# A change to a kernel

A Trainium2 kernel in Tile. Each change is traced through the code before it is run; then its result is given, and at the end why.

## The inputs

From the reference program:

~~~python
D_MODEL = 1024
BATCH = 1
SEQ = 1024
DEPTH = 1
PLE_DIM = 256
A_WIDTH = D_MODEL // 4
A_DK = 64
A_DV = 64
A_HEADS = A_WIDTH // A_DV
A_CHUNK = 16
B_WIDTH = D_MODEL // 4
B_CH = 64
B_GROUPS = B_WIDTH // B_CH
B_CHUNK = 128
C_WIDTH = D_MODEL // 2
C_NOPE = 64
C_ROPE = 32
C_V = 64
C_HEADS = C_WIDTH // C_V
C_Q_RANK = 384
C_KV_RANK = 256
Q_BLOCK = 128
ROPE_THETA = 10000.0
MIX_WIDTH = A_WIDTH + B_WIDTH + C_WIDTH
IN_SIZES = (A_WIDTH, A_WIDTH, A_WIDTH, A_WIDTH, B_WIDTH, B_WIDTH, C_Q_RANK, C_KV_RANK, C_ROPE)
IN_COLS = sum(IN_SIZES)
IN_SPLITS = tuple(int(s) for s in np.cumsum(IN_SIZES)[:-1])
D_FF = int(math.ceil(8 * D_MODEL / 3 / 256)) * 256
LN_EPS = 1e-5
RMS_EPS = 1e-6
DEEPNORM_ALPHA = (2 * DEPTH) ** 0.25
DEEPNORM_BETA = (8 * DEPTH) ** -0.25
kernel_name = "hybrid_hgrn2_sgu_mla_deepnorm"
_first_inputs = setup_inputs
_narrow_inputs = setup_inputs
~~~

The reference program's inputs, by name, type and shape:

~~~text
x: float32 [1, 1024, 1024]
p: float32 [1, 1, 1024, 256]
positions: int32 [1, 1024]
ln_in_g: float32 [1024]
ln_in_b: float32 [1024]
w_in: float32 [1, 1024, 2208]
hgrn_lb_logits: float32 [1, 256]
hgrn_norm_g: float32 [1, 256]
sgu_ln_g: float32 [1, 256]
sgu_ln_b: float32 [1, 256]
sgu_w_s: float32 [1, 4, 128, 128]
sgu_b_s: float32 [1, 4, 128]
mla_q_norm_g: float32 [1, 384]
mla_w_uq: float32 [1, 384, 768]
mla_kv_norm_g: float32 [1, 256]
mla_w_ukv: float32 [1, 256, 1024]
w_out: float32 [1, 1024, 1024]
ln1_g: float32 [1, 1024]
ln1_b: float32 [1, 1024]
w_gate_up: float32 [1, 1024, 5632]
w_down: float32 [1, 2816, 1024]
ple_w_gate: float32 [1, 1024, 1024]
ple_w_proj: float32 [1, 256, 1024]
ln2_g: float32 [1, 1024]
ln2_b: float32 [1, 1024]
~~~

## The kernel

This version passes the check below. Parts that the changes do not touch are left out, as marked.

~~~python
import math
from contextlib import ExitStack
import numpy as np
import concourse.bass as bass
import concourse.tile as tile
from concourse import mybir
F32 = mybir.dt.float32
F32R = mybir.dt.float32r
BF16 = mybir.dt.bfloat16
I32 = mybir.dt.int32
AF = mybir.ActivationFunctionType
ALU = mybir.AluOpType
AX = mybir.AxisListType
P = 128
S = 1024
D = 1024
NT = S // P
NK = D // P
FF = 2816
NF = FF // P
LN_EPS = 1e-5
RMS_EPS = 1e-6
ALPHA = 2.0 ** 0.25
QSCALE = 96.0 ** -0.5
NEG = -1e30
LEVELS = (1, 2, 4, 8, 16, 32, 64)
PARTS = ((0, 3), (3, 6), (6, 9), (9, 12), (12, 15), (15, 18), (18, 22))
INV2PI = 1.0 / (2.0 * math.pi)
PIECES = []
_rest = INV2PI
for _i in range(5):
    _step = 2.0 ** (-14 - 12 * _i)
    _c = round(_rest / _step) * _step
    PIECES.append(_c)
    _rest -= _c
MAG1 = 1.5 * 2.0 ** 35
MAG2 = 1.5 * 2.0 ** 23
def build(tc, A, out):
    nc = tc.nc
    ctx = ExitStack()
    with ctx:
        cp = ctx.enter_context(tc.tile_pool(name="cp", bufs=1))
        mp = ctx.enter_context(tc.tile_pool(name="mp", bufs=1))
        pp = ctx.enter_context(tc.tile_pool(name="pp", bufs=1, space=bass.MemoryType.PSUM))
        dp = ctx.enter_context(tc.tile_pool(name="dp", bufs=1, space=bass.MemoryType.DRAM))
        uid = [0]
        def nm(s):
            uid[0] += 1
            return f"{s}_{uid[0]}"
        def pg(shape=(P, 1024), dt=F32, n="pg"):
            return mp.tile(list(shape), dt, tag="pg", name=nm(n), bufs=8)
        def big(shape, dt=F32, n="big"):
            return mp.tile(list(shape), dt, tag="big", name=nm(n), bufs=4)
        def hslot(shape, dt=F32R, n="hs"):
            return mp.tile(list(shape), dt, tag="hs", name=nm(n), bufs=4)
        def smt(tag, bufs):
            def f(shape, dt=F32, n=tag):
                return mp.tile(list(shape), dt, tag=tag, name=nm(n), bufs=bufs)
            return f
        sm = smt("smM", 2)
        smX = smt("smX", 1)
        smS = smt("smS", 4)
        smH = smt("smH", 3)
        def ld(shape, dt=F32, n="ld"):
            return mp.tile(list(shape), dt, tag="ld", name=nm(n), bufs=2)
        def ti(tag, w=8, bufs=4):
            return mp.tile([P, w], F32, tag="ti" + tag, name=nm("ti" + tag), bufs=bufs)
        def psu(n="u"):
            return pp.tile([P, 1024], F32, tag="u", name=nm(n), bufs=2)
        def psb(n="b"):
            return pp.tile([P, 512], F32, tag="b", name=nm(n), bufs=2)
        def psc(n="c"):
            return pp.tile([P, 512], F32, tag="c", name=nm(n), bufs=1)
        def psd(n="d"):
            return pp.tile([P, 512], F32, tag="d", name=nm(n), bufs=1)
        def dram(shape, n):
            return dp.tile(list(shape), F32, name=nm(n))
        mm = nc.tensor.matmul
        act = nc.scalar.activation
        V = nc.vector
        G = nc.gpsimd
        dma = nc.sync.dma_start
        def sub_lo(eng, lo, src, hi):
            eng.tensor_tensor(out=lo, in0=src, in1=hi, op=ALU.subtract)
        npage = [0]
        def wpage(src, w=1024, gain=None):
            raw = mp.tile([P, 1024], F32, tag="raw", name=nm("raw"), bufs=3)
            dma(out=raw[:, :w], in_=src)
            hi = mp.tile([P, 1024], F32R, tag="W", name=nm("whi"), bufs=10)
            lo = mp.tile([P, 1024], F32R, tag="W", name=nm("wlo"), bufs=10)
            npage[0] += 1
            if gain is None:
                nc.scalar.copy(out=hi[:, :w], in_=raw[:, :w])
                sub_lo(G if npage[0] % 4 == 0 else V, lo[:, :w], raw[:, :w], hi[:, :w])
            else:
                act(out=hi[:, :w], in_=raw[:, :w], func=AF.Copy, scale=gain)
                V.scalar_tensor_tensor(out=lo[:, :w], in0=raw[:, :w], scalar=gain, in1=hi[:, :w],
                                       op0=ALU.mult, op1=ALU.subtract)
            return hi, lo
        def const(name, shape, dt=F32):
            t = cp.tile(list(shape), dt, name=nm(name))
            dma(out=t, in_=A[name])
            return t
        mhalf = cp.tile([P, 8], F32, name="mhalf")
        G.memset(mhalf, -0.5)
        def rstd_of(r, var, eps, mul=1.0):
            G.tensor_scalar(out=r, in0=var, scalar1=mul, scalar2=eps, op0=ALU.mult, op1=ALU.add)
            G.tensor_tensor(out=r, in0=r, in1=mhalf[:, :r.shape[1]], op=ALU.pow)
        def ln_stats(src, width, tag):
            k = width // min(width, 512)
            w = width // k
            st = mp.tile([P, k, 6], F32, tag="bn" + tag, name=nm("bnst"), bufs=1)
            for i in range(k):
                V.bn_stats(out=st[:, i, :], in_=src[:, i * w:(i + 1) * w])
            t = ti(tag)
            V.bn_aggr(out=t[:, 0:2], in_=st)
            rstd_of(t[:, 2:3], t[:, 1:2], LN_EPS)
            return t
        def ln_apply(dst, src, t, g, b, eng=None):
            if eng is not None:
                V.scalar_tensor_tensor(out=t[:, 3:4], in0=t[:, 0:1], scalar=-1.0, in1=t[:, 2:3],
                                       op0=ALU.mult, op1=ALU.mult)
                act(out=dst, in_=src, func=AF.Identity, scale=t[:, 2:3], bias=t[:, 3:4])
                V.tensor_tensor(out=dst, in0=dst, in1=g, op=ALU.mult)
                eng.tensor_tensor(out=dst, in0=dst, in1=b, op=ALU.add)
                return
            V.scalar_tensor_tensor(out=dst, in0=src, scalar=t[:, 0:1], in1=g, op0=ALU.subtract, op1=ALU.mult)
            V.scalar_tensor_tensor(out=dst, in0=dst, scalar=t[:, 2:3], in1=b, op0=ALU.mult, op1=ALU.add)
        def to_hT(src, t, hThi, hTlo):
            ps = psu("hT")
            for k in range(NK):
                nc.tensor.transpose(out=ps[:, k * P:(k + 1) * P], in_=src[:, k * P:(k + 1) * P], identity=ident)
            v = ps.rearrange("p (k n) -> p k n", k=NK)
            c = (t % 4) * P
            dh = hThi[t // 4][:, :, c:c + P]
            nc.scalar.copy(out=dh, in_=v)
            V.tensor_tensor(out=hTlo[t // 4][:, :, c:c + P], in0=v, in1=dh, op=ALU.subtract)
        def new_hT():
            hi = [hslot([P, NK, 512], n="hThi") for _ in range(2)]
            lo = [hslot([P, NK, 512], n="hTlo") for _ in range(2)]
            return hi, lo
        h_d = [dram([P, D], "h_d") for _ in range(NT)]
        pl_d = [dram([P, D], "pl_d") for _ in range(NT)]
        v_d = [dram([P, 2, 256], "v_d") for _ in range(NT // 2)]
        g_d = [dram([P, 2, 256], "g_d") for _ in range(NT // 2)]
        cn_d = [dram([P, 672], "cn_d") for _ in range(NT)]
        mix_d = [dram([4, P, NK, P], "mix_d") for _ in range(2)]
        qn_d = [dram([P, 2, S], "qn_d") for _ in range(4)]
        qr_d = [dram([P, 2, S], "qr_d") for _ in range(2)]
        kn_d = [dram([P, 2, S], "kn_d") for _ in range(4)]
        kr_d = dram([32, 2, S], "kr_d")
        pT = []
        wp = []
        def ple_pair(k):
            hl = big([P, 2, S], F32R, n="pT")
            for pairs, name, hi, lo, eng in ((pT, "pT", hl[:, 0, :], hl[:, 1, :], V),
                                             (wp, "w_pp", pg(dt=F32R, n="wph"), pg(dt=F32R, n="wpl"), G)):
                raw = mp.tile([P, 1024], F32, tag="raw", name=nm("raw"), bufs=3)
                dma(out=raw, in_=A[name][k])
                nc.scalar.copy(out=hi, in_=raw)
                sub_lo(eng, lo, raw, hi)
                pairs.append((hi, lo))
        def x_load(t):
            xt = pg(n="x")
            dma(out=xt, in_=A["x"][t])
            return xt
        xts = [x_load(0)]
        ple_pair(0)
        ple_pair(1)
        lnin = big([P, 2, D], n="lnin")
        dma(out=lnin[:, 0, :], in_=A["lnin"][0:1, :].partition_broadcast(P))
        dma(out=lnin[:, 1, :], in_=A["lnin"][1:2, :].partition_broadcast(P))
        ident = const("ident", [P, P])
        xts.append(x_load(1))
        hThi, hTlo = new_hT()
        def ple(t, hf):
            ps = (psc, psd)[hf]("ple")
            c = slice(hf * 512, hf * 512 + 512)
            tc_ = slice(t * P, (t + 1) * P)
            for k in range(2):
                mm(ps, pT[k][0][:, tc_], wp[k][0][:, c], start=(k == 0), stop=False)
                mm(ps, pT[k][0][:, tc_], wp[k][1][:, c], start=False, stop=False)
                mm(ps, pT[k][1][:, tc_], wp[k][0][:, c], start=False, stop=(k == 1))
            o = smH([P, 512], n="plo")
            nc.scalar.copy(out=o, in_=ps)
            dma(out=pl_d[t][:, c], in_=o)
        def w_in_T(i):
            return wpage(A["w_inT"][i])
        def nat_mm(ps, t, pages, width):
            n = 0
            for (hi, lo, ks) in pages:
                for j, k in enumerate(ks):
                    th = hThi[t // 4][:, k, (t % 4) * P:(t % 4 + 1) * P]
                    tl = hTlo[t // 4][:, k, (t % 4) * P:(t % 4 + 1) * P]
                    wh = hi[:, j * width:(j + 1) * width]
                    wl = lo[:, j * width:(j + 1) * width]
                    mm(ps, th, wh, start=(k == 0), stop=False)
                    mm(ps, th, wl, start=False, stop=False)
                    mm(ps, tl, wh, start=False, stop=(k == NK - 1))
# ... lines 200 to 210 left out
        def x_tile(t):
            xt = xts[t] if t < len(xts) else x_load(t)
            mv = ln_stats(xt, D, "l")
            ln_apply(xt, xt, mv, lnin[:, 0, :], lnin[:, 1, :], V)
            dma(out=h_d[t], in_=xt)
            to_hT(xt, t, hThi, hTlo)
        ai_pages = nat_pages("w_ai", 512, 2)
        norm_g = cp.tile([P, 256], F32, name="norm_g")
        dma(out=norm_g, in_=A["rows256"][0:1, 2, :].partition_broadcast(P))
# ... lines 220 to 232 left out
        dma(out=cmaskf, in_=A["cmask"])
        cmask = cp.tile([P, P], BF16, name="cmask")
        V.tensor_copy(out=cmask, in_=cmaskf)
        identb = cp.tile([P, P], BF16, name="identb")
        V.tensor_copy(out=identb, in_=ident)
        lbt = cp.tile([P, 8], F32, name="lbt")
        dma(out=lbt[:, 0:2], in_=A["lbl"])
        V.tensor_tensor(out=lbt[:, 2:4], in0=lbt[:, 0:2], in1=lbt[:, 0:2], op=ALU.subtract)
        act(out=lbt[:, 2:4], in_=lbt[:, 2:4], func=AF.Exp)
        V.reciprocal(out=lbt[:, 4:6], in_=lbt[:, 2:4])
        V.tensor_tensor(out=lbt[:, 4:6], in0=lbt[:, 4:6], in1=lbt[:, 2:4], op=ALU.mult)
        V.tensor_tensor(out=lbt[:, 6:8], in0=lbt[:, 4:6], in1=lbt[:, 4:6], op=ALU.subtract)
        V.tensor_scalar(out=lbt[:, 2:4], in0=lbt[:, 6:8], scalar1=-1.0, scalar2=1.0, op0=ALU.mult, op1=ALU.add)
        pos_i = const("pos", [P, NT], I32)
        invf = cp.tile([P, 16], F32, name="invf")
        dma(out=invf, in_=A["invf"][0:1, :].partition_broadcast(P))
        posf = cp.tile([P, NT], F32, name="posf")
        V.tensor_copy(out=posf, in_=pos_i)
        NP_ = len(PIECES)
# ... lines 252 to 255 left out
        V.tensor_tensor(out=ang.rearrange("p (t f) -> p t f", f=16),
                        in0=posf[:, :, None].to_broadcast([P, NT, 16]),
                        in1=invf[:, None, :].to_broadcast([P, NT, 16]), op=ALU.mult)
        angr = trg[:, 128:256].bitcast(F32R)
        V.tensor_copy(out=angr, in_=ang)
        V.tensor_tensor(out=ang, in0=ang, in1=angr, op=ALU.subtract)
        U = big([P, 2 * NP_, P], n="U")
# ... lines 263 to 270 left out
        V.tensor_reduce(out=turn, in_=U.rearrange("p i n -> p n i"), axis=AX.X, op=ALU.add)
        tr = trg[:, 384:512]
        V.tensor_scalar(out=tr, in0=turn, scalar1=MAG2, scalar2=MAG2, op0=ALU.add, op1=ALU.subtract)
        V.tensor_tensor(out=turn, in0=turn, in1=tr, op=ALU.subtract)
        V.tensor_scalar(out=turn, in0=turn, scalar1=2.0 * math.pi, scalar2=3.1415925, op0=ALU.mult, op1=ALU.min)
        V.tensor_scalar(out=turn, in0=turn, scalar1=-3.1415925, scalar2=None, op0=ALU.max)
        V.scalar_tensor_tensor(out=tr, in0=turn, scalar=-1.0, in1=turn, op0=ALU.mult, op1=ALU.max)
        V.tensor_scalar(out=tr, in0=tr, scalar1=-1.0, scalar2=math.pi / 2, op0=ALU.mult, op1=ALU.add)
        t3 = turn.rearrange("p (t f) -> p t f", f=16)
        c3 = tr.rearrange("p (t f) -> p t f", f=16)
        c4 = c3[:, :, None, :].to_broadcast([P, NT, 4, 16])
        t4 = t3[:, :, None, :].to_broadcast([P, NT, 4, 16])
# ... lines 283 to 286 left out
        CS = []
        for nmx, src in (("C", C4), ("S", S4)):
# ... lines 289 to 295 left out
        CT, ST = CS
        def T_mm(pss, page):
            hi, lo = page
            for k in range(NK):
                wh = hi[:, k * P:(k + 1) * P]
                wl = lo[:, k * P:(k + 1) * P]
                for hf in range(2):
                    mm(pss[hf], wh, hThi[hf][:, k, :], start=(k == 0), stop=False)
                    mm(pss[hf], wh, hTlo[hf][:, k, :], start=False, stop=False)
                for hf in range(2):
                    mm(pss[hf], wl, hThi[hf][:, k, :], start=False, stop=(k == NK - 1))
# ... lines 307 to 335 left out
        dma(out=mski, in_=A["lmask"])
        masks = cp.tile([P, 64 * len(LEVELS)], mybir.dt.uint8, name="masks")
        V.tensor_copy(out=masks, in_=mski)
# ... lines 339 to 350 left out
        HF = S // 2
        for hf in range(2):
# ... lines 353 to 356 left out
        T = [[Fg[g][:, hf * HF:(hf + 1) * HF] for hf in range(2)] for g in range(2)]
        Tl = [pg(n="Tl") for _ in range(2)]
        Toff = 0
        for li, l in enumerate(LEVELS):
# ... lines 361 to 387 left out
            Toff += n
        def put_mix(src, t, nt, k0, psf, smf):
            w = nt * 256
            ps = psf("mx")
            for j in range(2 * nt):
                nc.tensor.transpose(out=ps[:, j * P:(j + 1) * P], in_=src[:, j * P:(j + 1) * P], identity=ident)
            m = smf([P, 512], n="m")
            nc.scalar.copy(out=m[:, :w], in_=ps[:, :w])
            for j in range(nt):
                dma(out=mix_d[t // 4][t % 4 + j, :, k0:k0 + 2, :],
                    in_=m[:, j * 256:(j + 1) * 256].rearrange("p (k n) -> p k n", k=2))
# ... lines 399 to 437 left out
        dma(out=wsT, in_=A["wsT"])
        sgu_g = sgp[:, 512:768]
        sgu_b = sgp[:, 768:1024]
        dma(out=sgu_g, in_=A["rows256"][0:1, 0, :].partition_broadcast(P))
        dma(out=sgu_b, in_=A["rows256"][0:1, 1, :].partition_broadcast(P))
        triu = sm([P, P], n="triu")
        dma(out=triu, in_=A["triu"])
        G.tensor_tensor(out=wsT, in0=wsT, in1=triu[:, None, :].to_broadcast([P, 4, P]), op=ALU.mult)
# ... lines 446 to 507 left out
        V.tensor_scalar(out=gq, in0=gq, scalar1=QSCALE, scalar2=None, op0=ALU.mult)
# ... lines 509 to 512 left out
        dma(out=perm, in_=A["perm"])
# ... lines 514 to 532 left out
        def cq_of(a, k, c):
            return cqT[k][:, a, c]
        def ck_of(a, k, c):
            return ckT[:, a, k, c]
        def lat_T(pss, pages, col, cT, nk):
            for k in range(nk):
                hi, lo = pages[k]
# ... lines 540 to 547 left out
        def put_T(pss, dst):
            for hf in range(2):
                hl = pg([P, 2, 512], F32R, n="phl")
                nc.scalar.copy(out=hl[:, 0, :], in_=pss[hf])
                V.tensor_tensor(out=hl[:, 1, :], in0=pss[hf], in1=hl[:, 0, :], op=ALU.subtract)
                dma(out=dst[:, :, hf * 512:hf * 512 + 512], in_=hl.bitcast(F32))
# ... lines 554 to 556 left out
        for t in range(NT):
# ... lines 558 to 567 left out
            V.tensor_tensor(out=v4[:, :, 1, :], in0=p3, in1=v4[:, :, 0, :], op=ALU.subtract)
        def rotate(src, n, hf, dst):
            c = slice(hf * 512, hf * 512 + 512)
            a = smS([P, 512], n="ra")
# ... lines 572 to 581 left out
        def qk_load(h):
            qk = hslot([P, 4, S], n="qk")
            r0 = (h % 2) * 64
            r1 = (h % 4) * 32
            dma(out=qk[64:96, 0:2, :].bitcast(F32), in_=qr_d[h // 4][r1:r1 + 32])
            dma(out=qk[0:64, 2:4, :].bitcast(F32), in_=kn_d[h // 2][r0:r0 + 64])
            dma(out=qk[64:96, 2:4, :].bitcast(F32), in_=kr_d)
            dma(out=qk[0:64, 0:2, :].bitcast(F32), in_=qn_d[h // 2][r0:r0 + 64])
            return qk
        def q_rope(j):
            pu = psu("qa")
            pa = [pu[:, 0:512], pu[:, 512:1024]]
            lat_T(pa, uq, 512 + j * P, cq_of, 3)
            for hf in range(2):
                rotate(pa[hf], P, hf, qr_d[j])
        def k_nope(i):
            pss = [psb("kn"), psb("kn")]
            lat_T(pss, ukv, i * P, ck_of, 2)
            put_T(pss, kn_d[i])
        def q_nope(i):
            pu = psu("qn")
            pss = [pu[:, 0:512], pu[:, 512:1024]]
            lat_T(pss, uq, i * P, cq_of, 3)
            put_T(pss, qn_d[i])
# ... lines 606 to 608 left out
        for hf in range(2):
# ... lines 610 to 616 left out
        for h in range(8):
# ... lines 618 to 621 left out
            for ix, i in enumerate((1, 0, 2, 3)):
                PTh = big([P, 8, 256], F32R, n="PTh")
                PTl = big([P, 8, 256], F32R, n="PTl")
                for c in range(2):
# ... lines 626 to 651 left out
                    for j0 in range(0, qb + 1, 4):
                        j1 = min(qb + 1, j0 + 4)
                        npt[0] += 1
                        pt = (psb if npt[0] % 3 else psc)("pt")
                        for j in range(j0, j1):
                            nc.tensor.transpose(out=pt[:, (j - j0) * P:(j - j0 + 1) * P],
                                                in_=pr[:, j * P:(j + 1) * P], identity=ident)
                        w = (j1 - j0) * P
                        src = pt[:, :w].rearrange("p (j n) -> p j n", n=P)
                        dh = PTh[:, j0:j1, c * P:(c + 1) * P]
                        nc.scalar.copy(out=dh, in_=src)
                        V.tensor_tensor(out=PTl[:, j0:j1, c * P:(c + 1) * P], in0=src, in1=dh, op=ALU.subtract)
                if ix % 2 == 0:
                    pa = psd("av")
                co = (i % 2) * 256
                nj = 2 * i + 2
                for j in range(nj):
                    c0 = P if j == nj - 1 else 0
                    vs = V2[j // 4][:, j % 4, h * P:(h + 1) * P]
                    mm(pa[:, co + c0:co + 256], vs, PTh[:, j, c0:], start=(j == 0), stop=False)
                    mm(pa[:, co + c0:co + 256], vs, PTl[:, j, c0:], start=False, stop=(j == nj - 1))
                if ix % 2 == 1:
                    ta = smS([P, 512], n="ta")
                    nc.scalar.copy(out=ta[0:64, :], in_=pa[64:128, :])
                    V.tensor_tensor(out=ta[0:64, :], in0=pa[0:64, :], in1=ta[0:64, :], op=ALU.add)
                    dma(out=mix_d[i // 2][:, r0:r0 + 64, 4 + h // 2, :].rearrange("t r n -> r t n"),
                        in_=ta[0:64, :].rearrange("r (t n) -> r t n", n=P))
        r_t = [pg(n="r") for _ in range(NT)]
        ln1 = None
        for hf in range(2):
            wo = [wpage(A["w_out"][hf * 4 + u]) for u in range(4)]
            if hf == 1:
                ln1 = big([P, 2, D], n="ln1")
                dma(out=ln1[:, 0, :], in_=A["ln1"][0:1, :].partition_broadcast(P))
                dma(out=ln1[:, 1, :], in_=A["ln1"][1:2, :].partition_broadcast(P))
                h1hi, h1lo = new_hT()
            cs = slice(hf * 512, hf * 512 + 512)
            for t in range(NT):
                mx = big([P, 2, NK, P], F32R, n="mixT")
                mr = mx[:, 1].bitcast(F32)
                dma(out=mr, in_=mix_d[t // 4][t % 4])
                nc.scalar.copy(out=mx[:, 0], in_=mr)
                sub_lo(V, mx[:, 1], mr, mx[:, 0])
                hx = ld([P, 512], n="hx")
                dma(out=hx, in_=h_d[t][:, cs])
                ps = psb("op")
                for k in range(NK):
                    wh = wo[k // 2][0][:, (k % 2) * 512:(k % 2) * 512 + 512]
                    wl = wo[k // 2][1][:, (k % 2) * 512:(k % 2) * 512 + 512]
                    mm(ps, mx[:, 0, k, :], wh, start=(k == 0), stop=False)
                    mm(ps, mx[:, 0, k, :], wl, start=False, stop=False)
                    mm(ps, mx[:, 1, k, :], wh, start=False, stop=(k == NK - 1))
                V.scalar_tensor_tensor(out=r_t[t][:, cs], in0=hx, scalar=ALPHA, in1=ps, op0=ALU.mult, op1=ALU.add)
                if hf == 1:
                    mv = ln_stats(r_t[t], D, "l")
                    ln_apply(r_t[t], r_t[t], mv, ln1[:, 0, :], ln1[:, 1, :], G if t < 7 else V)
                    to_hT(r_t[t], t, h1hi, h1lo)
        hThi, hTlo = h1hi, h1lo
        for q in range(4):
            pg_ = [wpage(A["w_pg"][q * 2 + u]) for u in range(2)]
            cs = slice(q * 256, q * 256 + 256)
            for t in range(NT):
                pl = smH([P, 256], n="pl")
                dma(out=pl, in_=pl_d[t][:, cs])
                pgt = psb("pgt")
                nat_mm(pgt[:, :256], t, [(pg_[u][0], pg_[u][1], list(range(4 * u, 4 * u + 4))) for u in range(2)], 256)
                sg = smS([P, 256], n="sg")
                act(out=sg, in_=pgt[:, :256], func=AF.Sigmoid)
                V.tensor_tensor(out=sg, in0=pl, in1=sg, op=ALU.mult)
                V.scalar_tensor_tensor(out=r_t[t][:, cs], in0=r_t[t][:, cs], scalar=ALPHA, in1=sg,
                                       op0=ALU.mult, op1=ALU.add)
        for pi, (f0, f1) in enumerate(PARTS):
            last = pi == len(PARTS) - 1
            acts = []
            for f in range(f0, f1):
                wg = wpage(A["w_gu"][f])
                pgu = psu("gate")
                T_mm([pgu[:, 0:512], pgu[:, 512:1024]], wg)
                wu = wpage(A["w_gu"][NF + f])
                pup = [psb("up"), psb("up")]
                T_mm(pup, wu)
                ac = big([P, 2, S], F32R, n="act")
                for hf in range(2):
                    c = slice(hf * 512, hf * 512 + 512)
                    sl = sm([P, 512], n="sil")
                    act(out=sl, in_=pgu[:, c], func=AF.Silu)
                    V.tensor_tensor(out=sl, in0=pup[hf], in1=sl, op=ALU.mult)
                    nc.scalar.copy(out=ac[:, 0, c], in_=sl)
                    V.tensor_tensor(out=ac[:, 1, c], in0=sl, in1=ac[:, 0, c], op=ALU.subtract)
                acts.append(ac)
            wd = [wpage(A["w_dn"][f]) for f in range(f0, f1)]
            if last:
                ln2 = hslot([P, 2, D], F32, n="ln2")
                dma(out=ln2[:, 0, :], in_=A["ln2"][0:1, :].partition_broadcast(P))
                dma(out=ln2[:, 1, :], in_=A["ln2"][1:2, :].partition_broadcast(P))
            for t in range(NT):
                ps = psu("dn")
                tc_ = slice(t * P, (t + 1) * P)
                nf = f1 - f0
                for k in range(nf):
                    ah, al = acts[k][:, 0, tc_], acts[k][:, 1, tc_]
                    for hf in range(2):
                        c = slice(hf * 512, hf * 512 + 512)
                        mm(ps[:, c], ah, wd[k][0][:, c], start=(k == 0), stop=False)
                        mm(ps[:, c], ah, wd[k][1][:, c], start=False, stop=False)
                    for hf in range(2):
                        c = slice(hf * 512, hf * 512 + 512)
                        mm(ps[:, c], al, wd[k][0][:, c], start=False, stop=(k == nf - 1))
                V.tensor_tensor(out=r_t[t], in0=r_t[t], in1=ps, op=ALU.add)
                if last:
                    mv = ln_stats(r_t[t], D, "l")
                    ln_apply(r_t[t], r_t[t], mv, ln2[:, 0, :], ln2[:, 1, :])
                    dma(out=out[t], in_=r_t[t])
def _layout(inp):
    a = {k: np.asarray(v) for k, v in inp.items()}
    c = np.ascontiguousarray
    f32 = np.float32
    r = {}
    r["x"] = c(a["x"].reshape(NT, P, D))
    r["pT"] = c(a["p"].reshape(S, 256).T.reshape(2, P, S))
    r["pos"] = c(a["positions"].reshape(NT, P).T)
    r["lnin"] = c(np.stack([a["ln_in_g"], a["ln_in_b"]]))
    r["ln1"] = c(np.stack([a["ln1_g"][0], a["ln1_b"][0]]))
    r["ln2"] = c(np.stack([a["ln2_g"][0], a["ln2_b"][0]]))
    r["rows256"] = c(np.stack([a["sgu_ln_g"][0], a["sgu_ln_b"][0], a["hgrn_norm_g"][0]])[None])
    r["lbl"] = c(a["hgrn_lb_logits"][0].reshape(2, P).T)
    w = a["w_in"][0]
    cq, cf, ci, cg, bu, bv, q0, kv0, kr0 = 0, 256, 512, 768, 1024, 1280, 1536, 1920, 2176
    def tpages(m):
        n = m.shape[1] // P
        return c(m.reshape(m.shape[0] // P, P, n, P).transpose(2, 1, 0, 3).reshape(n, P, -1))
    def npages(m, per):
        k, wd = m.shape[0] // P, m.shape[1]
        m = m.reshape(k, P, wd)
        n = -(-k // per)
        o = np.zeros((n, P, per * wd), f32)
        for i in range(n):
            for j in range(per):
                if i * per + j < k:
                    o[i, :, j * wd:(j + 1) * wd] = m[i * per + j]
        return o
    r["w_inT"] = tpages(np.concatenate([w[:, cf:cf + 256], w[:, cq:cq + 256]], 1))
    r["w_ai"] = npages(w[:, ci:ci + 512], 2)
    r["w_b"] = npages(w[:, bu:bu + 512], 2)
    r["w_cq"] = npages(w[:, q0:q0 + 384], 2)
    r["w_ck"] = npages(w[:, kv0:kv0 + 288], 3)
    r["wsT"] = c(a["sgu_w_s"][0].transpose(2, 0, 1))
    r["bsT"] = c(a["sgu_b_s"][0].T)
# ... lines 800 to 803 left out
    rope = uq[:, :, 64:].reshape(384, 256)
    r["w_uq"] = c(np.concatenate([nope, rope], 1).reshape(3, P, 768))
    ukv = a["mla_w_ukv"][0].reshape(256, 8, 128)
    r["w_ukv"] = c(np.concatenate([ukv[:, :, :64].reshape(256, 512), ukv[:, :, 64:].reshape(256, 512)], 1)
                   .reshape(2, P, 1024))
    wo = a["w_out"][0]
    r["w_out"] = np.concatenate([npages(wo[:, :512], 2), npages(wo[:, 512:], 2)], 0)
    wg = a["ple_w_gate"][0]
    r["w_pg"] = np.concatenate([npages(wg[:, i * 256:(i + 1) * 256], 4) for i in range(4)], 0)
    wp = a["ple_w_proj"][0]
    r["w_pp"] = c(wp.reshape(2, P, D))
    r["w_gu"] = tpages(a["w_gate_up"][0])
    r["w_dn"] = c(a["w_down"][0].reshape(NF, P, D))
    r["ident"] = np.eye(P, dtype=f32)
    r["perm"] = c(np.eye(P, dtype=f32)[np.arange(P) ^ 16])
    r["invf"] = (f32(10000.0) ** (-np.arange(0, 32, 2, dtype=f32) / f32(32))).astype(f32)[None]
    s = np.arange(P)
    r["triu"] = (s[:, None] <= s[None, :]).astype(f32)
    r["cmask"] = np.where(s[None, :] <= s[:, None], f32(0), f32(NEG)).astype(f32)
    lm = []
    for l in LEVELS:
        tcol = s.reshape(-1, 2, l)[:, 1, :].reshape(-1)
        blk = tcol // (2 * l)
        ok = (s[:, None] // (2 * l) == blk[None, :]) & ((s[:, None] // l) % 2 == 0)
        lm.append(ok.astype(np.int32))
    r["lmask"] = c(np.concatenate(lm, 1))
    return r
def kernel(**inputs):
    import concourse.bacc as bacc
    from concourse.bass_utils import run_bass_kernel_spmd
    arrays = _layout(inputs)
    nc = bacc.Bacc("TRN2", target_bir_lowering=False, num_devices=1)
    A = {n: nc.dram_tensor(f"in_{n}_dram", v.shape, mybir.dt.from_np(v.dtype), kind="ExternalInput").ap()
         for n, v in arrays.items()}
    out = nc.dram_tensor("out_0_dram", (NT, P, D), F32, kind="ExternalOutput").ap()
# ... lines 839 to 843 left out
~~~

## The check

Each version is built for the chip and then run in the instruction-level simulator with its race detector on. The run must end, and the outputs must be finite and agree with the reference within bounds. A version can fail by a data race, a semaphore race, a deadlock, NaN or inf, wrong values, a read of memory that it has not written, or a refusal by the build. The simulator fills memory that was never written with NaN and refuses most reads of bytes that still belong to an earlier tile. Tile gives a tile its slot at its first write; tiles of one tag take their slots in the order in which the code first writes them, while other ready work may be reordered; a deadlock over slots is found when the kernel is built. The race detector takes semaphore waits and drains, with what follows from them, as order. Queue order serves between TensorE's matmuls and transposes, except in the row-tile case below; on another engine it does not order a compute instruction's write after an earlier compute instruction's read, whatever the distance. It also counts as data races, when nothing orders them, two engines on one PSUM bank and 32-partition quadrant, reads included; two matmuls from different row tiles of one tiling mode into one bank and quadrant; and two Pool instructions in which different Q7 cores both read or both write the same 16 partitions, the cores being counted from each operand's start partition. A wait on an engine's compute instruction covers its earlier compute instructions. Most reads of SBUF or PSUM bytes last written under another tensor's name are refused, padding included.

## Change 1, to the kernel above

~~~diff
--- before.py
+++ after.py
@@ -24,7 +24,6 @@
 QSCALE = 96.0 ** -0.5
 NEG = -1e30
 LEVELS = (1, 2, 4, 8, 16, 32, 64)
-PARTS = ((0, 3), (3, 6), (6, 9), (9, 12), (12, 15), (15, 18), (18, 22))
 INV2PI = 1.0 / (2.0 * math.pi)
 PIECES = []
 _rest = INV2PI
@@ -40,8 +39,10 @@
     ctx = ExitStack()
     with ctx:
         cp = ctx.enter_context(tc.tile_pool(name="cp", bufs=1))
-        mp = ctx.enter_context(tc.tile_pool(name="mp", bufs=1))
-        pp = ctx.enter_context(tc.tile_pool(name="pp", bufs=1, space=bass.MemoryType.PSUM))
+        wpool = ctx.enter_context(tc.tile_pool(name="wpool", bufs=1))
+        front = ExitStack()
+        mp = front.enter_context(tc.tile_pool(name="mp", bufs=1, reuse_waits="tile"))
+        pp = front.enter_context(tc.tile_pool(name="pp", bufs=1, space=bass.MemoryType.PSUM, reuse_waits="tile"))
         dp = ctx.enter_context(tc.tile_pool(name="dp", bufs=1, space=bass.MemoryType.DRAM))
         uid = [0]
         def nm(s):
@@ -64,7 +65,7 @@
         def ld(shape, dt=F32, n="ld"):
             return mp.tile(list(shape), dt, tag="ld", name=nm(n), bufs=2)
         def ti(tag, w=8, bufs=4):
-            return mp.tile([P, w], F32, tag="ti" + tag, name=nm("ti" + tag), bufs=bufs)
+            return cp.tile([P, w], F32, tag="ti" + tag, name=nm("ti" + tag), bufs=bufs)
         def psu(n="u"):
             return pp.tile([P, 1024], F32, tag="u", name=nm(n), bufs=2)
         def psb(n="b"):
@@ -84,10 +85,10 @@
             eng.tensor_tensor(out=lo, in0=src, in1=hi, op=ALU.subtract)
         npage = [0]
         def wpage(src, w=1024, gain=None):
-            raw = mp.tile([P, 1024], F32, tag="raw", name=nm("raw"), bufs=3)
+            raw = wpool.tile([P, 1024], F32, tag="raw", name=nm("raw"), bufs=3)
             dma(out=raw[:, :w], in_=src)
-            hi = mp.tile([P, 1024], F32R, tag="W", name=nm("whi"), bufs=10)
-            lo = mp.tile([P, 1024], F32R, tag="W", name=nm("wlo"), bufs=10)
+            hi = wpool.tile([P, 1024], F32R, tag="W", name=nm("whi"), bufs=10)
+            lo = wpool.tile([P, 1024], F32R, tag="W", name=nm("wlo"), bufs=10)
             npage[0] += 1
             if gain is None:
                 nc.scalar.copy(out=hi[:, :w], in_=raw[:, :w])
@@ -109,7 +110,7 @@
         def ln_stats(src, width, tag):
             k = width // min(width, 512)
             w = width // k
-            st = mp.tile([P, k, 6], F32, tag="bn" + tag, name=nm("bnst"), bufs=1)
+            st = cp.tile([P, k, 6], F32, tag="bn" + tag, name=nm("bnst"), bufs=1)
             for i in range(k):
                 V.bn_stats(out=st[:, i, :], in_=src[:, i * w:(i + 1) * w])
             t = ti(tag)
@@ -155,7 +156,7 @@
             hl = big([P, 2, S], F32R, n="pT")
             for pairs, name, hi, lo, eng in ((pT, "pT", hl[:, 0, :], hl[:, 1, :], V),
                                              (wp, "w_pp", pg(dt=F32R, n="wph"), pg(dt=F32R, n="wpl"), G)):
-                raw = mp.tile([P, 1024], F32, tag="raw", name=nm("raw"), bufs=3)
+                raw = wpool.tile([P, 1024], F32, tag="raw", name=nm("raw"), bufs=3)
                 dma(out=raw, in_=A[name][k])
                 nc.scalar.copy(out=hi, in_=raw)
                 sub_lo(eng, lo, raw, hi)
@@ -676,92 +677,304 @@
                     V.tensor_tensor(out=ta[0:64, :], in0=pa[0:64, :], in1=ta[0:64, :], op=ALU.add)
                     dma(out=mix_d[i // 2][:, r0:r0 + 64, 4 + h // 2, :].rearrange("t r n -> r t n"),
                         in_=ta[0:64, :].rearrange("r (t n) -> r t n", n=P))
-        r_t = [pg(n="r") for _ in range(NT)]
-        ln1 = None
+        front.close()
+        h1_d = [dram([P, D], "h1_d") for _ in range(NT)]
+        hT_d = [dram([P, NK, P], "hT_d") for _ in range(NT)]
+        r_d = [dram([P, D], "r_d") for _ in range(NT)]
+        a_d = [[dram([P, 2, 512], "a_d") for _ in range(7)] for _ in range(NF // 2)]
+        def split(hi, lo, src):
+            nc.scalar.copy(out=hi, in_=src)
+            sub_lo(V, lo, src, hi)
+        mid = ExitStack()
+        hb = mid.enter_context(tc.tile_pool(name="hb", bufs=1, reuse_waits="tile"))
+        pb = mid.enter_context(tc.tile_pool(name="pb", bufs=1, space=bass.MemoryType.PSUM, reuse_waits="tile"))
+        def block(n):
+            return hb.tile([P, 2, 4, 512], F32R, tag="HB", name=nm(n), bufs=4)
+        def ps_(tag, n):
+            return pb.tile([P, 512], F32, tag=tag, name=nm(n), bufs=2)
+        op_ctx = ExitStack()
+        op = op_ctx.enter_context(tc.tile_pool(name="op", bufs=1, reuse_waits="tile"))
+        r_t = [op.tile([P, 512], F32, tag="r0", name=nm("r"), bufs=NT) for _ in range(NT)]
+        HB = None
+        ln1 = op.tile([P, 2, D], F32, tag="ln1", name="ln1t", bufs=1)
+        dma(out=ln1[:, 0, :], in_=A["ln1"][0:1, :].partition_broadcast(P))
+        dma(out=ln1[:, 1, :], in_=A["ln1"][1:2, :].partition_broadcast(P))
         for hf in range(2):
             wo = [wpage(A["w_out"][hf * 4 + u]) for u in range(4)]
             if hf == 1:
-                ln1 = big([P, 2, D], n="ln1")
-                dma(out=ln1[:, 0, :], in_=A["ln1"][0:1, :].partition_broadcast(P))
-                dma(out=ln1[:, 1, :], in_=A["ln1"][1:2, :].partition_broadcast(P))
-                h1hi, h1lo = new_hT()
+                HB = {(i, j): block(f"B{i}{j}") for i in range(2) for j in range(2)}
             cs = slice(hf * 512, hf * 512 + 512)
             for t in range(NT):
-                mx = big([P, 2, NK, P], F32R, n="mixT")
+                mx = op.tile([P, 2, NK, P], F32R, tag="mix", name=nm("mixT"), bufs=2)
                 mr = mx[:, 1].bitcast(F32)
                 dma(out=mr, in_=mix_d[t // 4][t % 4])
                 nc.scalar.copy(out=mx[:, 0], in_=mr)
                 sub_lo(V, mx[:, 1], mr, mx[:, 0])
-                hx = ld([P, 512], n="hx")
+                hx = op.tile([P, 512], F32, tag="hx", name=nm("hx"), bufs=2)
                 dma(out=hx, in_=h_d[t][:, cs])
-                ps = psb("op")
+                ps = ps_("Z", "op")
                 for k in range(NK):
                     wh = wo[k // 2][0][:, (k % 2) * 512:(k % 2) * 512 + 512]
                     wl = wo[k // 2][1][:, (k % 2) * 512:(k % 2) * 512 + 512]
                     mm(ps, mx[:, 0, k, :], wh, start=(k == 0), stop=False)
                     mm(ps, mx[:, 0, k, :], wl, start=False, stop=False)
                     mm(ps, mx[:, 1, k, :], wh, start=False, stop=(k == NK - 1))
-                V.scalar_tensor_tensor(out=r_t[t][:, cs], in0=hx, scalar=ALPHA, in1=ps, op0=ALU.mult, op1=ALU.add)
-                if hf == 1:
-                    mv = ln_stats(r_t[t], D, "l")
-                    ln_apply(r_t[t], r_t[t], mv, ln1[:, 0, :], ln1[:, 1, :], G if t < 7 else V)
-                    to_hT(r_t[t], t, h1hi, h1lo)
-        hThi, hTlo = h1hi, h1lo
-        for q in range(4):
-            pg_ = [wpage(A["w_pg"][q * 2 + u]) for u in range(2)]
-            cs = slice(q * 256, q * 256 + 256)
-            for t in range(NT):
-                pl = smH([P, 256], n="pl")
+                if hf == 0:
+                    V.scalar_tensor_tensor(out=r_t[t], in0=hx, scalar=ALPHA, in1=ps, op0=ALU.mult, op1=ALU.add)
+                    continue
+                h1 = op.tile([P, D], F32, tag="h1", name=nm("h1"), bufs=2)
+                nc.gpsimd.tensor_copy(out=h1[:, 0:512], in_=r_t[t])
+                V.scalar_tensor_tensor(out=h1[:, cs], in0=hx, scalar=ALPHA, in1=ps, op0=ALU.mult, op1=ALU.add)
+                mv = ln_stats(h1, D, "l")
+                ln_apply(h1, h1, mv, ln1[:, 0, :], ln1[:, 1, :], G if t < 7 else V)
+                dma(out=h1_d[t], in_=h1)
+                pt = pb.tile([P, 1024], F32, tag="T", name=nm("hT"), bufs=1)
+                for k in range(NK):
+                    nc.tensor.transpose(out=pt[:, k * P:(k + 1) * P], in_=h1[:, k * P:(k + 1) * P], identity=ident)
+                pv = pt.rearrange("p (k n) -> p k n", k=NK)
+                raw = op.tile([P, NK, P], F32, tag="hTr", name=nm("hTr"), bufs=2)
+                nc.scalar.copy(out=raw, in_=pv)
+                dma(out=hT_d[t], in_=raw)
+                c = slice((t % 4) * P, (t % 4 + 1) * P)
+                for i in range(2):
+                    ks = slice(4 * i, 4 * i + 4)
+                    split(HB[i, t // 4][:, 0, :, c], HB[i, t // 4][:, 1, :, c], raw[:, ks, :])
+        op_ctx.close()
+        gu_ctx = ExitStack()
+        gu = gu_ctx.enter_context(tc.tile_pool(name="gu", bufs=1, reuse_waits="tile"))
+        def t2(tag, bufs, n=None):
+            return gu.tile([P, 512], F32, tag=tag, name=nm(n or tag), bufs=bufs)
+        TB = {}
+        def sums_of_h(c4, todo):
+            c = slice(c4 * P, (c4 + 1) * P)
+            ra = gu.tile([P, NK, P], F32, tag="act", name=nm("ra"), bufs=3)
+            dma(out=ra, in_=hT_d[c4])
+            rb = gu.tile([P, NK, P], F32, tag="act", name=nm("rb"), bufs=3)
+            dma(out=rb, in_=hT_d[4 + c4])
+            t1 = t2("S", 3, "t1").rearrange("p (k n) -> p k n", n=P)
+            G.tensor_tensor(out=t1, in0=rb[:, 0:4], in1=ra[:, 0:4], op=ALU.subtract)
+            split(TB[1][:, 0, :, c], TB[1][:, 1, :, c], t1)
+            s2 = t2("S", 3, "t2").rearrange("p (k n) -> p k n", n=P)
+            G.tensor_tensor(out=s2, in0=rb[:, 4:8], in1=t1, op=ALU.subtract)
+            split(TB[2][:, 0, :, c], TB[2][:, 1, :, c], s2)
+            t4 = t2("S", 3, "t4").rearrange("p (k n) -> p k n", n=P)
+            G.tensor_tensor(out=t4, in0=ra[:, 4:8], in1=s2, op=ALU.subtract)
+            split(TB[4][:, 0, :, c], TB[4][:, 1, :, c], t4)
+        def sum3_of_h(c4):
+            c = slice(c4 * P, (c4 + 1) * P)
+            rb = gu.tile([P, NK, P], F32, tag="act", name=nm("rb"), bufs=3)
+            dma(out=rb, in_=hT_d[4 + c4])
+            t3 = t2("S", 3, "t3").rearrange("p (k n) -> p k n", n=P)
+            G.tensor_tensor(out=t3, in0=rb[:, 4:8], in1=rb[:, 0:4], op=ALU.subtract)
+            split(TB[3][:, 0, :, c], TB[3][:, 1, :, c], t3)
+        for i in (1, 2, 4):
+            TB[i] = gu.tile([P, 2, 4, 512], F32R, tag="TB", name=nm(f"T{i}"), bufs=3)
+        n = 0
+        for hf in range(2):
+            wq = [wpage(A["w_pg"][hf * 4 + u]) for u in range(4)]
+            cs = slice(hf * 512, hf * 512 + 512)
+            for t in (4, 5, 6, 7, 0, 1, 2, 3):
+                pl = t2("cp", 3, "pl")
                 dma(out=pl, in_=pl_d[t][:, cs])
-                pgt = psb("pgt")
-                nat_mm(pgt[:, :256], t, [(pg_[u][0], pg_[u][1], list(range(4 * u, 4 * u + 4))) for u in range(2)], 256)
-                sg = smS([P, 256], n="sg")
-                act(out=sg, in_=pgt[:, :256], func=AF.Sigmoid)
+                hx = t2("g", 2, "hx")
+                dma(out=hx, in_=h1_d[t][:, cs])
+                ps = ps_("Z", "pgt")
+                c = slice((t % 4) * P, (t % 4 + 1) * P)
+                for k in range(NK):
+                    b = HB[k // 4, t // 4]
+                    wh = wq[k // 2][0][:, (k % 2) * 512:(k % 2) * 512 + 512]
+                    wl = wq[k // 2][1][:, (k % 2) * 512:(k % 2) * 512 + 512]
+                    mm(ps, b[:, 0, k % 4, c], wh, start=(k == 0), stop=False)
+                    mm(ps, b[:, 0, k % 4, c], wl, start=False, stop=False)
+                    mm(ps, b[:, 1, k % 4, c], wh, start=False, stop=(k == NK - 1))
+                sg = t2("q", 2, "sg")
+                act(out=sg, in_=ps, func=AF.Sigmoid)
                 V.tensor_tensor(out=sg, in0=pl, in1=sg, op=ALU.mult)
-                V.scalar_tensor_tensor(out=r_t[t][:, cs], in0=r_t[t][:, cs], scalar=ALPHA, in1=sg,
-                                       op0=ALU.mult, op1=ALU.add)
-        for pi, (f0, f1) in enumerate(PARTS):
-            last = pi == len(PARTS) - 1
-            acts = []
-            for f in range(f0, f1):
-                wg = wpage(A["w_gu"][f])
-                pgu = psu("gate")
-                T_mm([pgu[:, 0:512], pgu[:, 512:1024]], wg)
-                wu = wpage(A["w_gu"][NF + f])
-                pup = [psb("up"), psb("up")]
-                T_mm(pup, wu)
-                ac = big([P, 2, S], F32R, n="act")
-                for hf in range(2):
-                    c = slice(hf * 512, hf * 512 + 512)
-                    sl = sm([P, 512], n="sil")
-                    act(out=sl, in_=pgu[:, c], func=AF.Silu)
-                    V.tensor_tensor(out=sl, in0=pup[hf], in1=sl, op=ALU.mult)
-                    nc.scalar.copy(out=ac[:, 0, c], in_=sl)
-                    V.tensor_tensor(out=ac[:, 1, c], in0=sl, in1=ac[:, 0, c], op=ALU.subtract)
-                acts.append(ac)
-            wd = [wpage(A["w_dn"][f]) for f in range(f0, f1)]
+                V.scalar_tensor_tensor(out=sg, in0=hx, scalar=ALPHA, in1=sg, op0=ALU.mult, op1=ALU.add)
+                dma(out=r_d[t][:, cs], in_=sg)
+                n += 1
+                if n % 3 == 0 and n <= 12:
+                    sums_of_h(n // 3 - 1, None)
+        TB[3] = block("T3")
+        for c4 in range(4):
+            sum3_of_h(c4)
+        HOP = {1: HB[0, 0], 2: HB[1, 0], 3: HB[1, 1], 4: TB[4], 5: TB[1], 6: TB[2], 7: TB[3]}
+        def wpair(src, pool=None, tag="W", bufs=10):
+            w = (pool or wpool).tile([P, 2, 512], F32R, tag=tag, name=nm("wp"), bufs=bufs)
+            split(w[:, 0, :], w[:, 1, :], src)
+            return w
+        def block_sums(a11, a12, a21, a22, sign, new):
+            s1 = new("s1")
+            s2 = new("s2")
+            s3 = new("s3")
+            s4 = new("s4")
+            if sign > 0:
+                G.tensor_tensor(out=s1, in0=a21, in1=a22, op=ALU.add)
+                G.tensor_tensor(out=s2, in0=s1, in1=a11, op=ALU.subtract)
+                G.tensor_tensor(out=s3, in0=a11, in1=a21, op=ALU.subtract)
+                G.tensor_tensor(out=s4, in0=a12, in1=s2, op=ALU.subtract)
+                return {1: a11, 2: a12, 7: s3, 6: s2, 4: a22, 5: s1, 3: s4}
+            G.tensor_tensor(out=s1, in0=a12, in1=a11, op=ALU.subtract)
+            G.tensor_tensor(out=s2, in0=a22, in1=s1, op=ALU.subtract)
+            G.tensor_tensor(out=s3, in0=a22, in1=a12, op=ALU.subtract)
+            G.tensor_tensor(out=s4, in0=a21, in1=s2, op=ALU.subtract)
+            return {1: a11, 2: a21, 7: s3, 6: s2, 4: s4, 5: s1, 3: a22}
+        ORDER = (1, 2, 7, 6, 4, 5, 3)
+        BANK = {1: "Y", 6: "Y", 5: "Y", 3: "Y", 2: "Z", 7: "W", 4: "W"}
+        OPENS = (1, 2, 7)
+        class Group:
+            def __init__(self, f):
+                pages = []
+                for src in (A["w_gu"][f], A["w_gu"][NF + f]):
+                    raw = wpool.tile([P, 1024], F32, tag="raw", name=nm("raw"), bufs=3)
+                    dma(out=raw, in_=src)
+                    pages.append(raw)
+                g, u = pages
+                ops = block_sums(g[:, :512], g[:, 512:], u[:, :512], u[:, 512:], 1, lambda n: t2("S", 3, n))
+                self.w = {m: wpair(ops[m]) for m in ORDER}
+                self.ps = {}
+                self.x = gu.tile([P, 1024], F32, tag="act", name=nm("x"), bufs=3)
+            def product(self, m):
+                bank = BANK[m]
+                if m in OPENS:
+                    self.ps[bank] = ps_(bank, bank)
+                o = self.ps[bank]
+                w, b = self.w[m], HOP[m]
+                for k in range(4):
+                    ks = slice(k * P, (k + 1) * P)
+                    mm(o, w[:, 0, ks], b[:, 0, k, :], start=(m in OPENS and k == 0), stop=False, skip_group_check=True)
+                    mm(o, w[:, 0, ks], b[:, 1, k, :], start=False, stop=False, skip_group_check=True)
+                    mm(o, w[:, 1, ks], b[:, 0, k, :], start=False, stop=(k == 3), skip_group_check=True)
+                x = self.x
+                if m in (1, 7, 6):
+                    c = t2("cp", 3)
+                    nc.scalar.copy(out=c, in_=o)
+                    setattr(self, f"c{m}", c)
+                elif m == 2:
+                    self.g0 = t2("g", 2)
+                    V.tensor_tensor(out=self.g0, in0=o, in1=self.c1, op=ALU.add)
+                    act(out=self.g0, in_=self.g0, func=AF.Silu)
+                elif m == 4:
+                    V.tensor_tensor(out=x[:, :512], in0=o, in1=self.c6, op=ALU.add)
+                    V.tensor_tensor(out=x[:, :512], in0=x[:, :512], in1=self.g0, op=ALU.mult)
+                elif m == 5:
+                    V.tensor_tensor(out=x[:, 512:], in0=o, in1=self.c7, op=ALU.add)
+                elif m == 3:
+                    g1 = t2("g", 2)
+                    act(out=g1, in_=o, func=AF.Silu)
+                    V.tensor_tensor(out=x[:, 512:], in0=x[:, 512:], in1=g1, op=ALU.mult)
+        def down_operands(j, x0, x1):
+            ops = block_sums(x0[:, :512], x1[:, :512], x0[:, 512:], x1[:, 512:], 1, lambda n: t2("q", 2, n))
+            for m in ORDER:
+                st = gu.tile([P, 2, 512], F32R, tag="st", name=nm("st"), bufs=2)
+                split(st[:, 0, :], st[:, 1, :], ops[m])
+                dma(out=a_d[j][m - 1], in_=st.bitcast(F32))
+        prev = None
+        done = []
+        def finish(g):
+            g.product(3)
+            done.append(g.x)
+            if len(done) % 2 == 0:
+                j = len(done) // 2 - 1
+                down_operands(j, done[2 * j], done[2 * j + 1])
+        for f in range(NF):
+            g = Group(f)
+            g.product(1)
+            if prev is not None:
+                finish(prev)
+            for m in ORDER[1:-1]:
+                g.product(m)
+            prev = g
+        finish(prev)
+        gu_ctx.close()
+        mid.close()
+        dn_ctx = ExitStack()
+        dn = dn_ctx.enter_context(tc.tile_pool(name="dn", bufs=1, reuse_waits="tile"))
+        pd = dn_ctx.enter_context(tc.tile_pool(name="pd", bufs=1, space=bass.MemoryType.PSUM, reuse_waits="tile"))
+        DBUFS = {"Y": 4, "Z": 2, "W": 2}
+        r_t = [None] * NT
+        nw = [0]
+        def d2(tag, bufs, n=None):
+            return dn.tile([P, 512], F32, tag=tag, name=nm(n or tag), bufs=bufs)
+        class Down:
+            def __init__(self, i, at, bt):
+                self.i, self.at, self.bt, self.ps = i, at, bt, {}
+                for t in (i, i + 4):
+                    if r_t[t] is None:
+                        r_t[t] = dn.tile([P, D], F32, tag="r", name=nm("r"), bufs=NT)
+                        dma(out=r_t[t], in_=r_d[t])
+            def product(self, m):
+                bank = BANK[m]
+                if m in OPENS:
+                    self.ps[bank] = pd.tile([P, 512], F32, tag=bank, name=nm("d" + bank), bufs=DBUFS[bank])
+                o = self.ps[bank]
+                cs = slice(self.i * P, (self.i + 1) * P)
+                n = len(self.at)
+                for k in range(n):
+                    a, b = self.at[k][m], self.bt[k][m]
+                    mm(o, a[:, 0, cs], b[:, 0, :], start=(m in OPENS and k == 0), stop=False, skip_group_check=True)
+                    mm(o, a[:, 0, cs], b[:, 1, :], start=False, stop=False, skip_group_check=True)
+                    mm(o, a[:, 1, cs], b[:, 0, :], start=False, stop=(k == n - 1), skip_group_check=True)
+                r0, r1 = r_t[self.i], r_t[self.i + 4]
+                r = {1: r0[:, :512], 2: r0[:, :512], 7: r1[:, 512:], 6: r1[:, :512], 4: r1[:, :512],
+                     5: r1[:, 512:], 3: r0[:, 512:]}[m]
+                if m in (1, 7, 6):
+                    c = d2("cp", 6)
+                    nc.scalar.copy(out=c, in_=o)
+                    G.tensor_tensor(out=r, in0=r, in1=c, op=ALU.add)
+                else:
+                    V.tensor_tensor(out=r, in0=r, in1=o, op=ALU.add)
+        pending = []
+        def close_pair(pair, last):
+            for d in pair:
+                d.product(3)
             if last:
-                ln2 = hslot([P, 2, D], F32, n="ln2")
-                dma(out=ln2[:, 0, :], in_=A["ln2"][0:1, :].partition_broadcast(P))
-                dma(out=ln2[:, 1, :], in_=A["ln2"][1:2, :].partition_broadcast(P))
-            for t in range(NT):
-                ps = psu("dn")
-                tc_ = slice(t * P, (t + 1) * P)
-                nf = f1 - f0
-                for k in range(nf):
-                    ah, al = acts[k][:, 0, tc_], acts[k][:, 1, tc_]
-                    for hf in range(2):
-                        c = slice(hf * 512, hf * 512 + 512)
-                        mm(ps[:, c], ah, wd[k][0][:, c], start=(k == 0), stop=False)
-                        mm(ps[:, c], ah, wd[k][1][:, c], start=False, stop=False)
-                    for hf in range(2):
-                        c = slice(hf * 512, hf * 512 + 512)
-                        mm(ps[:, c], al, wd[k][0][:, c], start=False, stop=(k == nf - 1))
-                V.tensor_tensor(out=r_t[t], in0=r_t[t], in1=ps, op=ALU.add)
-                if last:
-                    mv = ln_stats(r_t[t], D, "l")
-                    ln_apply(r_t[t], r_t[t], mv, ln2[:, 0, :], ln2[:, 1, :])
-                    dma(out=out[t], in_=r_t[t])
+                for d in pair:
+                    for t in (d.i, d.i + 4):
+                        mv = ln_stats(r_t[t], D, "l")
+                        ln_apply(r_t[t], r_t[t], mv, ln2[0], ln2[1])
+                        dma(out=out[t], in_=r_t[t])
+        chunks = [(0, 1), (2, 3), (4, 5), (6, 7), (8, 9), (10,)]
+        ln2 = None
+        for ci, js in enumerate(chunks):
+            last = ci == len(chunks) - 1
+            at, bt = [], []
+            for j in js:
+                raws = []
+                for f in (2 * j, 2 * j + 1):
+                    raw = wpool.tile([P, 1024], F32, tag="raw", name=nm("raw"), bufs=3)
+                    dma(out=raw, in_=A["w_dn"][f])
+                    raws.append(raw)
+                w0, w1 = raws
+                ops = block_sums(w0[:, :512], w0[:, 512:], w1[:, :512], w1[:, 512:], -1, lambda n: d2("S", 4, n))
+                b = {}
+                for m in ORDER:
+                    nw[0] += 1
+                    b[m] = wpair(ops[m]) if nw[0] % 17 < 10 else wpair(ops[m], dn, "WC", 7)
+                bt.append(b)
+                a = {}
+                for m in ORDER:
+                    a[m] = dn.tile([P, 2, 512], F32R, tag="A", name=nm("A"), bufs=17)
+                    dma(out=a[m].bitcast(F32), in_=a_d[j][m - 1])
+                at.append(a)
+            if last:
+                ln2 = []
+                for u in range(2):
+                    raw = wpool.tile([P, 1024], F32, tag="raw", name=nm("ln2"), bufs=3)
+                    dma(out=raw, in_=A["ln2"][u:u + 1, :].partition_broadcast(P))
+                    ln2.append(raw)
+            for p in range(2):
+                pair = [Down(2 * p + q, at, bt) for q in range(2)]
+                for d in pair:
+                    d.product(1)
+                if pending:
+                    close_pair(*pending.pop())
+                for m in ORDER[1:-1]:
+                    for d in pair:
+                        d.product(m)
+                pending.append((pair, last))
+        close_pair(*pending.pop())
+        dn_ctx.close()
 def _layout(inp):
     a = {k: np.asarray(v) for k, v in inp.items()}
     c = np.ascontiguousarray
@@ -809,7 +1022,7 @@
     wo = a["w_out"][0]
     r["w_out"] = np.concatenate([npages(wo[:, :512], 2), npages(wo[:, 512:], 2)], 0)
     wg = a["ple_w_gate"][0]
-    r["w_pg"] = np.concatenate([npages(wg[:, i * 256:(i + 1) * 256], 4) for i in range(4)], 0)
+    r["w_pg"] = np.concatenate([npages(wg[:, :512], 2), npages(wg[:, 512:], 2)], 0)
     wp = a["ple_w_proj"][0]
     r["w_pp"] = c(wp.reshape(2, P, D))
     r["w_gu"] = tpages(a["w_gate_up"][0])
~~~

### Trace

1. Hunks, in order.
- `PARTS` is removed.
- New SBUF pool `wpool`; `mp` and `pp` move to a `front` stack with `reuse_waits="tile"`.
- `ti` tiles move to `cp`.
- `wpage`: tags `raw` (3) and `W` (10) move to `wpool`.
- `bn` tiles move to `cp`.
- `ple_pair`: `raw` moves to `wpool`.
- Tail rewritten: `front.close()`, DRAM `h1_d`, `hT_d`, `r_d`, `a_d`; pools `hb`, `op`, `gu`, `dn`; PSUM pools `pb` (Z, T, Y, W) and `pd` (Y, Z, W); gate/up and down become seven-product block multiplies.
- `_layout`: `w_pg` becomes two 512-wide halves, two k-blocks per page.

2. SBUF per partition. Does each phase fit? The Trainium skill, "SBUF — State Buffer", gives about 208 KiB usable.
- `wpool`: 3×4 + 10×4 = 52 KiB. `hb`: 4×16 = 64 KiB.
- `op`: r0 16, ln1 8, mix 16, hx 4, h1 8, hTr 8 = 60. Phase total 176.
- `gu`: act 12, S 6, TB 48, cp 6, g 4, q 4, st 8 = 88. Phase total 204 KiB = 208,896 B.
- Printed `cp` tiles: mhalf 32, ident 512, norm_g 1024, cmask 256, identb 256, lbt 32, pos 32, invf 64, posf 32, masks 448, `til` 128, `bnl` 64 = 2,880 B. Sum 211,776 B against about 212,800 B, about 1,000 B spare.
- `dn`: r 32, A 68, WC 28, S 8, cp 12 = 148, plus 52 = 200 KiB.
Further `cp` tiles may be in left-out lines, so the `gu` total is not final; the printed lines fit.

3. PSUM. `pb`: Z 2 + T 2 (one 1024-wide tile) + Y 2 + W 2 = 8 banks. `pd`: 4 + 2 + 2 = 8. `front.close()` and `mid.close()` precede them. Each matmul output is at most 512 fp32. GpSimd operands (`r_t`, `h1`, `ra`, `rb`, `raw`, `x`, `c`) are all SBUF. Each VectorE instruction has at most one PSUM input.

4. Out-projection. hf=0 writes all of `r_t[t]`; hf=1 copies it to `h1[:, 0:512]` and writes `h1[:, 512:1024]`, so `ln_stats(h1, ...)` reads written bytes. `HB[i, t//4]` columns `c` = 0:128 … 384:512 are filled for t = 0..7, both i. `W`: 8 tiles per half in 10 slots; hf=1's third tile waits for hf=0's matmuls, which need nothing from hf=1. No cycle.

5. PLE gate. Page `hf*4+u` holds k = 2u, 2u+1 at offsets 0 and 512, matching `wq[k // 2]` and `(k % 2) * 512`. `sums_of_h` runs at n = 3, 6, 9, 12 with c4 = 0..3, covering all columns of TB[1], TB[2], TB[4]. It holds 2 of 3 `act` slots and 3 of 3 `S` slots, each released by its own `split`.

6. `TB[3] = block("T3")` is a fifth `HB` tile in 4 slots. Is one free? `HOP` keeps `HB[0, 0]`, `HB[1, 0]`, `HB[1, 1]`. `HB[0, 1]` is last read at hf=1, t=7 of the gate loop, so its slot is released there.

7. Gate/up algebra. t1 = B12−B11, s2 = B22−t1, t3 = B22−B12, t4 = B21−s2 (negated T4). Bank Y: P1 (`c1`), +P6 (`c6`), +P5, +P3. Z: P2. W: P7 (`c7`), then −P4.
- g0 = P1+P2 = gate, tokens 0:512.
- `x[:, :512]` = P7−P4+P1+P6 = up, tokens 0:512.
- `x[:, 512:]` = P1+P6+P5+P7 = up, second half.
- g1 = P1+P6+P5+P3 = gate, second half.
All four match the Winograd form. `start` is true only at `m in OPENS and k == 0`, and each tile owns its bank, so the Trainium skill, "PSUM — Partial Sum Buffer", applies: later matmuls add where the bit is set, and hardware allows synchronised mid-group reads.

8. `Group` slots. `block_sums(..., lambda n: t2("S", 3, n))` makes four sums in 3 slots. s1, s2, s3 take them; does s4 get one? `W` tiles are first written in `ORDER` 1, 2, 7, 6, 4, 5, 3. The third, m=7, reads s3 only, on ScalarE and VectorE, and needs nothing from s4. That frees s3's slot and s4 proceeds. `W`: 7 new plus the previous group's `w[3]` = 8 of 10. `cp`: c1, c7, c6 = 3 of 3. `g`: at most 2. `act`: x0, x1 held, x2 first written at group 2's `product(4)`: 3 of 3.

9. `down_operands`, first call j=0, from `finish` of group 1. The same helper gets `lambda n: t2("q", 2, n)`: four sums in 2 slots. Does the release of step 8 still happen?
- `s1 = a21 + a22` takes slot 0. `s2 = s1 - a11` takes slot 1. `s3 = a11 - a21` needs a `q` slot.
- The map is `{1: a11, 2: a12, 7: s3, 6: s2, 4: a22, 5: s1, 3: s4}`.
- s1's last reader is `split(st[:, 0, :], st[:, 1, :], ops[m])` at m=5, the first write of the sixth `st` tile.
- `st` tiles share one tag and are first written in code order: 1, 2, 7, 6, 4, 5, 3. The third, m=7, reads s3.
- So s1 is released only after st(5), st(5) follows st(7), st(7) needs s3, and s3 needs a slot.
- s2's readers include `s4 = a12 - s2`; s4 has tag `q` and is first written after s3. Its other reader, st(6), also follows st(7). So s2 is not released either.
Both slots are held by tiles whose release depends on s3, and s3 waits for one of them. No reordering of other ready work breaks this, since both orders are same-tag first-write orders. This is a cycle over slots on every schedule.

10. Down phase, briefly. `d2("S", 4, n)` gives four slots for four sums. `A`: 14 new plus 2 pending m=3 tiles = 16 of 17. Weights: chunk 0 uses nw 1–9 in `W`, 10–14 in `WC`; chunk 1 uses 15, 16, 27, 28 in `WC` and 17–26 in `W`. With nw 7 pending that is 11 in 10; nw 26 is m=4, needed only after `close_pair` releases nw 7, and `product(1)` needs only nw 15 and 22. It clears. Y: two pending plus two new = 4. The `r` map gives C11 = P1+P2, C21 = (P1+P6)+(P7−P4), C22 = P7+(P1+P6+P5), C12 = Y's final sum, as required. `r_d` and `a_d` are fully written before these reads.

11. Left out, in whole or in part: `nat_pages`, `sgu`, `hgrn_out`, `lat_T`, `rotate`, `kernel`, `_layout`; what `reuse_waits` does is left open. The verdict does not rest on them.

12. Weighing. Algebra, PSUM count and written-before-read checks close. Step 9 is certain: tag `q` with 2 slots cannot hold s1, s2 and s3, and a deadlock over slots is found at build, before any simulated access. The only rival is the margin of about 1,000 B in step 2, which depends on unprinted tiles and ranks below. The forecast is a slot deadlock in `down_operands`.

Verdict before the run: it deadlocks (chance of passing: 4 in 100).

### Result

The version deadlocked.

~~~text
DeadlockException: Deadlock detected!
Tile s3_1425_7112 (needed by I-7116, InstTensorTensor from kernel.py::814) is waiting for a slot of tag 'q' of pool 'gu' (bufs=2); all of that tag's slots are held by s1_1423_7110, s2_1424_7111.
Tile x_1452_7251 (needed by I-7339, InstTensorTensor from kernel.py::858) is waiting for a slot of tag 'act' of pool 'gu' (bufs=3); all of that tag's slots are held by x_1376_6822, x_1397_6943, x_1419_7079.
Tile cp_1492_7483 (needed by I-7484, InstTensorCopy from kernel.py::851) is waiting for a slot of tag 'cp' of pool 'gu' (bufs=3); all of that tag's slots are held by cp_1459_7311, cp_1460_7325, cp_1476_7401.
Tile raw_1550_7836 (needed by I-7837, InstDMACopy from kernel.py::830) is waiting for a slot of tag 'raw' of pool 'wpool' (bufs=3); all of that tag's slots are held by raw_1516_7662, raw_1517_7664, raw_1549_7834.
Tile Y_1508_7560 (needed by I-7561, InstMatmult from kernel.py::845) is waiting for a slot of tag 'Y' of pool 'pb' (bufs=2); all of that tag's slots are held by Y_1453_7252, Y_1475_7388.
Tile W_1513_7606 (needed by I-7607, InstMatmult from kernel.py::845) is waiting for a slot of tag 'W' of pool 'pb' (bufs=2); all of that tag's slots are held by W_1458_7298, W_1491_7470.
Tile wp_1522_7674 (needed by I-7675, InstTensorCopy from kernel.py::686) is waiting for a slot of tag 'W' of pool 'wpool' (bufs=10); all of that tag's slots are held by wp_1451_7248, wp_1471_7378, wp_1472_7381, wp_1473_7384, wp_1500_7538, wp_1502_7544, wp_1503_7547, wp_1504_7550, wp_1505_7553, wp_1506_7556.
Tile s4_1521_7669 (needed by I-7673, InstTensorTensor from kernel.py::815) is waiting for a slot of tag 'S' of pool 'gu' (bufs=3); all of that tag's slots are held by s1_1518_7666, s2_1519_7667, s3_1520_7668.
If the tiles on a line above must be live at the same time, raise bufs= for their tag or give some of them another tag.
  line 1052, in kernel: with tile.TileContext(nc, schedule_with_timeline_sim=True) as tc:
~~~

## Trying a fix

Step 9 already found this fault. The message's first line, s3_1425_7112 waiting on tag 'q' of pool 'gu' (bufs=2) held by s1_1423_7110 and s2_1424_7111, is that cycle in down_operands; the other lines queue behind it. With the sums written in this order a third slot is needed, and tag S has three.

~~~diff
--- before.py
+++ after.py
@@ -865,5 +865,5 @@
                     V.tensor_tensor(out=x[:, 512:], in0=x[:, 512:], in1=g1, op=ALU.mult)
         def down_operands(j, x0, x1):
-            ops = block_sums(x0[:, :512], x1[:, :512], x0[:, 512:], x1[:, 512:], 1, lambda n: t2("q", 2, n))
+            ops = block_sums(x0[:, :512], x1[:, :512], x0[:, 512:], x1[:, 512:], 1, lambda n: t2("S", 3, n))
             for m in ORDER:
                 st = gu.tile([P, 2, 512], F32R, tag="st", name=nm("st"), bufs=2)
~~~

s1, s2 and s3 now fit, st(7) frees s3, and s4 follows. The sums of Group f precede these in tag S and leave through its seven W tiles, which need 8 of 10 slots without finish(prev). Space does not grow, whereas a third q slot of 2,048 B would exceed the margin of about 1,000 B. The down phase's slot counts close on a recount, chunk 4's nw 67 included. What remains is value accuracy and left-out lines, a small risk. Chance of passing: 87 in 100.

The patched version passed the check.

The pass confirms that three `S` slots suffice for `down_operands`, beside `Group`'s sums; the patched version was not run on a chip. The patch cures the fault: `s3` now has a slot while `s1` and `s2` are live, and that slot frees through the m=7 split alone, which lets `s4` in. It keeps the change whole, but gives up a separate tag: the next `Group`'s sums now share three slots with these.

## Why change 1 failed

The deciding rule is the check's, that tiles of one tag are first written in code order, and with it that a slot is held until its tile's last access, here its last reader. In `block_sums` with a positive sign, three sums must therefore be live at once before any can go. Before the change no such helper existed: each `sil` tile went straight into its `act` tile, with no chain of same-tag sums.

On a chip. The build stops while the instructions are being ordered, so no program exists and nothing reaches a chip.

The trace in hindsight. Step 9 decided it: it gave the cycle through the `st` order, which the message does not print. One detail of step 5 is wrong: not every slot there is released by its own `split`. `ra` and `rb` are read only by the subtractions, and `t1` and `s2` are also read by the next subtraction; all of them still free within the call, so nothing turned on it. Step 2's margin of about 1,000 B rested on `cp` tiles that may stand in left-out lines; the patched version keeps the same pools, tags and slot counts and passed, which settles that the space fits. That pass also bears out, in the build and the simulator, that the slots of steps 8 and 10 suffice and that the block algebra of step 7 holds. Step 11 left `reuse_waits` open without resting on it.

To carry over. When a helper allocates more same-tag temporaries in a row than their tag has slots, as here once it was reused with a smaller `bufs`, follow each temporary to its last reader through the write order of the consuming tag. Check that one slot frees without needing the tile that waits for it.
